# A change to a kernel

A Trainium2 kernel in raw Bass for eight cores. Each change is traced through the code before it is run; then its result is given, and at the end why.

## The inputs

From the reference program:

~~~python
D_MODEL = 2048
BATCH = 8
SEQ = 2048
DEPTH = 4
CHUNK = 64
QBLK = 128
EPS = 1e-6
A_HEADS = 8
A_NOPE = 128
A_ROPE = 64
A_VDIM = 128
A_QLORA = 512
A_KVLORA = 256
ROPE_THETA = 10000.0
B_HEADS = 8
B_HDIM = 128
B_PREV = 8
B_BAND = (B_PREV + 1) * CHUNK
REL_CLIP = 128
SG_WIDTH = D_MODEL
SG_GROUPS = 8
SG_LEN = 128
A_WIDTH = A_HEADS * A_VDIM
B_WIDTH = B_HEADS * B_HDIM
AB_WIDTH = A_WIDTH + B_WIDTH
AB_IN = A_QLORA + A_KVLORA + A_ROPE + 3 * B_WIDTH + AB_WIDTH
N_EVEN = (DEPTH + 1) // 2
N_ODD = DEPTH // 2
kernel_name = "hybrid_mla_bandattn_gmlp_sandwich_adaln"
def setup_inputs(seed: int = 0) -> dict:
    key = jax.random.key(seed)
    ks = jax.random.split(key, 20)
    f32 = jnp.float32
    nrm = lambda k, shp, s: jax.random.normal(k, shp, f32) * s
    return {
        "x": nrm(ks[0], (BATCH, SEQ, D_MODEL), 1.0),
        "c": nrm(ks[1], (BATCH, D_MODEL), 1.0),
        "w_mod": nrm(ks[2], (DEPTH, D_MODEL, 3 * D_MODEL), 0.5 * D_MODEL ** -0.5),
        "b_mod": nrm(ks[3], (DEPTH, 3 * D_MODEL), 0.01),
        "g_pre": 1.0 + nrm(ks[4], (DEPTH, D_MODEL), 0.05),
        "g_post": 1.0 + nrm(ks[5], (DEPTH, D_MODEL), 0.05),
        "ab_w_in": nrm(ks[6], (N_EVEN, D_MODEL, AB_IN), D_MODEL ** -0.5),
        "a_g_q": 1.0 + nrm(ks[7], (N_EVEN, A_QLORA), 0.05),
        "a_w_uq": nrm(ks[8], (N_EVEN, A_QLORA, A_HEADS * (A_NOPE + A_ROPE)), A_QLORA ** -0.5),
        "a_g_kv": 1.0 + nrm(ks[9], (N_EVEN, A_KVLORA), 0.05),
        "a_w_ukv": nrm(ks[10], (N_EVEN, A_KVLORA, A_HEADS * (A_NOPE + A_VDIM)), A_KVLORA ** -0.5),
        "b_rel_bias": nrm(ks[11], (N_EVEN, B_HEADS, 2 * REL_CLIP + 1), 0.5),
        "ab_w_out": nrm(ks[12], (N_EVEN, AB_WIDTH, D_MODEL), AB_WIDTH ** -0.5),
        "sg_w_in": nrm(ks[13], (N_ODD, D_MODEL, 3 * SG_WIDTH), D_MODEL ** -0.5),
        "sg_ln_g": 1.0 + nrm(ks[14], (N_ODD, SG_WIDTH), 0.05),
        "sg_ln_b": nrm(ks[15], (N_ODD, SG_WIDTH), 0.01),
        "sg_w_s": nrm(ks[16], (N_ODD, SG_GROUPS, SG_LEN, SG_LEN), 0.5 * SG_LEN ** -0.5),
        "sg_b_s": 1.0 + nrm(ks[17], (N_ODD, SG_GROUPS, SG_LEN), 0.05),
        "sg_w_out": nrm(ks[18], (N_ODD, SG_WIDTH, D_MODEL), SG_WIDTH ** -0.5),
    }
~~~

## The kernel

This version passes the check below. Parts that the changes do not touch are left out, as marked.

~~~python
import numpy as np
from contextlib import ExitStack
import concourse.bass as bass
import concourse.mybir as mybir
from concourse.bass_utils import run_bass_kernel_spmd
F32 = mybir.dt.float32
BF16 = mybir.dt.bfloat16
AF = mybir.ActivationFunctionType
ALU = mybir.AluOpType
AX = mybir.AxisListType
S = 2048
D = 2048
# ... lines 13 to 15 left out
class Sema:
# ... lines 17 to 22 left out
    def up(self, key, by=1):
        self.n += by
        self.values[key] = self.n
        return by
    def also(self, key):
        self.values[key] = self.n
    def at(self, key):
        return self.values.get(key, 0) if self.first else self.values[key]
class Engine:
    def __init__(self, e):
        self.e = e
        self.seen = {}
    def wait_ge(self, sema, key, less=0):
        v = sema.at(key) - less
        if v > self.seen.get(sema.name, 0):
            self.seen[sema.name] = v
            self.e.wait_ge(sema.h, v)
class Banks:
# ... lines 41 to 46 left out
    def put(self, b, key):
        old = self.held.get(b)
        self.held[b] = key
        self.of[key] = b
        if old is None or self.first:
            return self.sema["mm"], "start"
        return self.sema[self.out[old]], ("out", old)
    def at(self, key):
        return self.of.get(key, 0) if self.first else self.of[key]
    def taken(self, key, sema):
        self.out[key] = sema.name
        sema.also(("out", key))
class Slabs:
    def __init__(self):
        self.held = {}
    def put(self, buf, key):
        old = self.held.get(buf)
        self.held[buf] = key
        return "start" if old is None else ("done", old)
# ... lines 66 to 85 left out
IN_SLABS = (("bq0", "bq", 0, 832), ("bq1", "bq", 4, 1344), ("bk0", "bk", 0, 1856), ("bk1", "bk", 4, 2368),
# ... lines 87 to 107 left out
def attn_items():
    items = []
    for p in range(8):
        for g in range(4):
            tiles = []
            if p < 4:
                for kt in range(4 * g + 4):
                    c0 = 0 if kt < 4 * g else (kt - 4 * g) * 128
                    tiles.append((p, g, kt, c0, 512 - c0, 8 if kt >= 4 * g else -1))
            else:
                for u in range(8):
                    if 4 * g - 4 + u >= 0:
                        c0 = 0 if u < 4 else 128 * (u - 4)
                        tiles.append((p, g, 4 * g - 4 + u, c0, 128 * (u + 1) if u < 4 else 512 - c0, u))
            for k, tile in enumerate(tiles):
                items.append(tile + (k == len(tiles) - 1, k == len(tiles) - 1 and g == 3))
# ... lines 124 to 159 stand in the diff
            6: (32768, None, 36864, 40960, 45056, 49184), 7: (61472, None, 24576, 28672, 65568, 70784)}
def program(tables):
    nc = bass.Bass("TRN2", target_bir_lowering=False)
# ... lines 163 to 206 left out
    with es:
        def sb(name, shape, dt):
            return es.enter_context(nc.sbuf_tensor(name, list(shape), dt))
        A = sb("A", [128, 16 * 2048], BF16)
        A3 = A[:].rearrange("p (k t) -> p k t", t=2048)
        AR = sb("AR", [128, 142 * 512], BF16)
        WB = [AR[:, 8192 * i:8192 * (i + 1)] for i in range(4)]
        V2 = AR[:, 32768:40960]
        V3 = AR[:, 40960:49152]
        SL = [AR[:, 32768 + 4096 * i:32768 + 4096 * (i + 1)] for i in range(8)]
        HB = [AR[:, 65536 + 2048 * i:65536 + 2048 * (i + 1)] for i in range(2)]
        bn = AR[:, 69632:70656].bitcast(F32)
        PS = es.enter_context(nc.psum_tensor("PS", [128, 4096], F32))
        identb = sb("identb", [128, 128], BF16)
        onesb = sb("onesb", [128, 128], BF16)
        onesf = sb("onesf", [128, 128], F32)
        ccol_t = sb("ccol_t", [128, 16], F32)
# ... lines 224 to 229 stand in the diff
        csF = sb("csF", [128, 16], F32)
        est = AR[:, 70656:70720].bitcast(F32)
        recb = AR[:, 70720:70768].bitcast(F32)
# ... lines 233 to 238 left out
        def bank(b):
            return PS[:, b * 512:(b + 1) * 512]
# ... lines 241 to 260 left out
        def pair(p, what, n=4096):
            c = PAIR_BUF[p][("q", "qr", "k", "g", "v", "b").index(what)]
            return AR[:, c:c + n]
        def hq(p):
            return pair(p, "q").rearrange("p (h t) -> p h t", t=2048)
        def hqr(p):
            return pair(p, "qr").rearrange("p (h t) -> p h t", t=2048)
        def hk(p):
            return pair(p, "k").rearrange("p (h t) -> p h t", t=2048)
        def hv(p):
            return pair(p, "v", 4128).rearrange("p (t h c) -> p t h c", h=2, c=129)
        def hg(p):
            return pair(p, "g").rearrange("p (t h c) -> p t h c", h=2, c=128)
# ... lines 274 to 280 stand in the diff
            return AR[:, c:c + 1024].rearrange("p (t h c) -> p t h c", h=2, c=128)
# ... lines 282 to 294 stand in the diff
        bsr = H32(11)
        bsrow = H32(12)[0:1, :]
        def sgb(k):
# ... lines 298 to 304 left out
        mm = sema("mm")
        mm.values["start"] = 0
        act_done = sema("act_done")
        dve_done = sema("dve_done")
        pool_done = sema("pool_done")
# ... lines 310 to 323 left out
        ld_pair = [{n: sema("ld_%s%d" % (n, p)) for n in ("q", "qr", "k", "v", "g", "b")} for p in range(2)]
# ... lines 325 to 328 left out
        banks = Banks(tables, semas)
# ... lines 330 to 346 left out
        def pe_program(e):
# ... lines 348 to 361 left out
            def transposes(n, t):
                pe.wait_ge(pool_done, ("h", n, t))
                for q in range(2):
                    pe.wait_ge(*banks.put(6 + q, ("tr", n, t, q)))
                    tp = bank(6 + q).bitcast(BF16)
                    for j in range(8):
                        fc = 8 * q + j
                        ins = e.transpose(tp[:, j * 128:(j + 1) * 128], HB[t % 2][:, fc * 128:(fc + 1) * 128], identb[:])
                    ins.then_inc(mm.h, mm.up(("tr", n, t, q)))
# ... lines 371 to 375 left out
            def out_stage(l):
                for u, (t, cg) in enumerate(OUT_UNITS):
# ... lines 378 to 384 left out
                    else:
                        pe.wait_ge(pool_done, ("sp", l, t, 3))
                    pe.wait_ge(*banks.put(b, key))
                    for kc in range(16):
                        ins = e.matmul(bank(b), A3[:, kc, t * 128:(t + 1) * 128], wv[:, kc, :], start=kc == 0, stop=kc == 15)
                    ins.then_inc(mm.h, mm.up(key))
# ... lines 391 to 398 left out
            def fm_block(key, nkc, lhs, rhs):
                b0 = nfm()
                for tg in range(4):
                    pe.wait_ge(*banks.put(b0 + tg, key + (tg,)))
# ... lines 403 to 434 left out
            def lowrank_units(l, t):
                pe.wait_ge(act_done, ("hT", l - 1, t))
                for name, n in (("q", 512), ("kv", 384)):
# ... lines 438 to 444 left out
                    pe.wait_ge(*banks.put(b, key))
                    for kc in range(16):
                        ins = e.matmul(bank(b)[:, 0:n], A3[:, kc, t * 128:(t + 1) * 128], wv[:, kc, :], start=kc == 0, stop=kc == 15)
                    ins.then_inc(mm.h, mm.up(key))
# ... lines 449 to 451 left out
            def lowrank_turn(l, t):
# ... lines 453 to 456 left out
                pe.wait_ge(*banks.put(b, key))
                tp = bank(b).bitcast(BF16)
                for j in range(7):
                    ins = e.transpose(tp[:, j * 128:(j + 1) * 128], tq(t)[:, j * 128:(j + 1) * 128], identb[:])
                ins.then_inc(mm.h, mm.up(key))
# ... lines 462 to 477 left out
            def even_projection(l):
# ... lines 479 to 487 left out
                for i in range(32):
# ... lines 489 to 491 left out
                    pe.wait_ge(*banks.put(b, key))
                    for kc in range(2):
                        ins = e.matmul(bank(b), cn[:, 4 + kc, t * 128:(t + 1) * 128], wkv4[:, kc, 4 * half:4 * half + 4, 128:256],
                                       start=kc == 0, stop=kc == 1)
                    ins.then_inc(mm.h, mm.up(key))
# ... lines 497 to 506 left out
                for s in range(40):
                    name, fam, blk0, c0 = IN_SLABS[s // 4]
# ... lines 509 to 516 left out
                    else:
                        for t in range(4 * (s % 4), 4 * (s % 4) + 4):
                            b = nb()
                            key = (fam, l, 16 * blk0 + t)
                            pe.wait_ge(*banks.put(b, key))
                            for kc in range(16):
                                ins = e.matmul(bank(b), A3[:, kc, t * 128:(t + 1) * 128], wv[:, kc, :], start=kc == 0, stop=kc == 15)
                            ins.then_inc(mm.h, mm.up(key))
                    if s % 4 == 3:
                        mm.also(("done", w))
            def attention(l):
                opened = {}
                for step in range(STEPS):
                    if step < len(ITEMS):
                        p, g, kt, c0, N, u, last, final = ITEMS[step]
                        q0 = g * 512 + c0
                        for k in range(SCORE_AT[step][1]):
                            pe.wait_ge(*banks.put(SCORE_AT[step][0] + k, ("s", l, step, k)))
                        ld = ld_pair[p % 2]
                        pe.wait_ge(ld["q"], (l, p))
                        pe.wait_ge(ld["k"], (l, p))
                        for h in range(2):
                            ins = e.matmul(sbank(step)[:, h, 0:N], hk(p)[:, h, kt * 128:(kt + 1) * 128], hq(p)[:, h, q0:q0 + N],
                                           start=True, stop=p >= 4)
                        if p < 4:
                            pe.wait_ge(ld["qr"], (l, p))
                            for h in range(2):
# ... lines 544 to 567 stand in the diff
                            mm.also(("obd", l, p, g, closes(ITEMS[it])))
# ... lines 569 to 578 stand in the diff
                        ins.then_inc(mm.h, mm.up(("ytr", l, p, g)))
            def odd_projection(l):
                tick = 0
                k = 0
                for fc in range(16):
                    cg, cb = fc // 4, fc % 4
                    for it in fc_units(fc):
                        if it is None:
                            continue
                        kind, tg = it
# ... lines 589 to 594 left out
                        pe.wait_ge(*banks.put(b, key))
                        for kc in range(16):
                            ins = e.matmul(bank(b), wv[:, kc, cb * 128:(cb + 1) * 128], A3[:, kc, tg * 512:(tg + 1) * 512],
                                           start=kc == 0, stop=kc == 15)
                        ins.then_inc(mm.h, mm.up(key))
# ... lines 600 to 611 left out
            def spatial_turn(l):
                pe.wait_ge(dve_done, ("wsmask", l))
                for half in range(2):
                    b = b6()
                    key = ("wsT", l, half)
                    pe.wait_ge(*banks.put(b, key))
                    for j in range(4):
                        ins = e.matmul(bank(b)[:, j * 128:(j + 1) * 128], wsb[:, half * 4 + j, :], identb[:], start=True, stop=True)
                    ins.then_inc(mm.h, mm.up(key))
                pe.wait_ge(ld_bs, l)
                for half in range(2):
                    b = b6()
                    key = ("bsr", l, half)
                    pe.wait_ge(*banks.put(b, key))
                    e.matmul(bank(b), onesf[0:1, :], bsrow[0:1, half * 512:(half + 1) * 512], start=True, stop=True
                             ).then_inc(mm.h, mm.up(key))
            def spatial_sums(l):
                for half in range(2):
# ... lines 630 to 632 left out
                    pe.wait_ge(*banks.put(b, key))
                    for j in range(4):
                        ins = e.matmul(bank(b)[:, j * 128:(j + 1) * 128], onesb[:], wsT[:, half * 4 + j, :], start=True, stop=True)
                    ins.then_inc(mm.h, mm.up(key))
            def spatial(l, n, q):
# ... lines 638 to 640 left out
                pe.wait_ge(*banks.put(b, ("spm", l, n, q)))
                for j in range(4):
                    fc = 4 * q + j
                    ins = e.matmul(bank(b)[:, j * 128:(j + 1) * 128], vn[:, fc * 128:(fc + 1) * 128], wsT[:, fc // 2, :],
                                   start=True, stop=True)
                ins.then_inc(mm.h, mm.up(("spm", l, n, q)))
            def odd_values(l):
                for u in range(64):
# ... lines 649 to 658 left out
                    pe.wait_ge(*banks.put(b, key))
                    for kc in range(16):
                        ins = e.matmul(bank(b), A3[:, kc, t * 128:(t + 1) * 128], wv[:, kc, :], start=kc == 0, stop=kc == 15)
                    ins.then_inc(mm.h, mm.up(key))
# ... lines 663 to 677 left out
        def act_program(e):
# ... lines 679 to 800 left out
            def take_values(key):
                if not on_dve(key, key[2]):
# ... lines 803 to 806 left out
                    e.activation(out=vst(s)[:, :, 0:128], in_=bank(banks.at(key)).rearrange("p (h c) -> p h c", c=128), func=AF.Copy
                                 ).then_inc(act_done.h, act_done.up(("e", key)))
                    banks.taken(key, act_done)
            def attention(l):
# ... lines 811 to 822 stand in the diff
                        banks.taken(("s", l, it, k), act_done)
            def odd_projection(l):
                tick = 0
                k = 0
                for fc in range(16):
                    for it in fc_units(fc):
                        if it is None:
                            continue
                        kind, tg = it
                        if kind == "g":
# ... lines 833 to 836 left out
                            else:
                                act.wait_ge(pool_done, ("h", l - 1, 15))
# ... lines 839 to 844 left out
            def odd_values(l):
                for t in range(16):
# ... lines 847 to 855 left out
                    for cg in range(4):
                        key = ("v", l, t, cg)
                        e.activation(out=H(14 + t % 2)[:, cg * 512:(cg + 1) * 512], in_=bank(banks.at(key)), func=AF.Identity,
                                     bias=bn[:, c + 28:c + 29], scale=bn[:, c + 27:c + 28]
# ... lines 860 to 871 left out
        def dve_program(e):
# ... lines 873 to 887 left out
            def out_stage(l):
                for u, (t, cg) in enumerate(OUT_UNITS):
# ... lines 890 to 894 left out
                    if l + 1 < DEPTH and t >= 2:
                        dve.wait_ge(pool_done, ("h", l, t - 2))
# ... lines 897 to 963 left out
            def mod_finish(stage, j):
# ... lines 965 to 968 left out
                for c in range(4):
                    key = ("mod", l, kind, c)
                    dve.wait_ge(mm, ("mod", l, kind, 3))
                    e.tensor_tensor(acc[:, c * 512:(c + 1) * 512], bank(banks.at(key))[0:1, :], mblock(stage, i)[0:1, c * 512:(c + 1) * 512],
                                    ALU.add).then_inc(dve_done.h, dve_done.up(("mk", stage, j, 16)))
# ... lines 974 to 982 left out
                else:
                    e.tensor_tensor(acc, acc, mblock(stage, i + 1)[0:1, :], ALU.mult).then_inc(dve_done.h, dve_done.up(("mk", stage, j, 17)))
                dve_done.also(("row", l, kind))
            def lowrank(l, t):
# ... lines 987 to 993 left out
                e.tensor_tensor(rot, kv[:, 256:384], cst(t), ALU.mult).then_inc(dve_done.h, dve_done.up(("erot", l, t)))
# ... lines 995 to 1002 left out
            def lowrank_take(l, t):
                i = l // 2
                key = ("etr", l, t)
                tp = bank(banks.at(key)).bitcast(BF16)
                dve.wait_ge(mm, key)
                if l > 0:
                    dve.wait_ge(pool_done, ("h", l - 1, 15))
# ... lines 1010 to 1014 left out
                e.tensor_copy(KR[:, t * 128:(t + 1) * 128], tp[:, 768:896]).then_inc(dve_done.h, dve_done.up(("kr", l, t)))
# ... lines 1016 to 1034 left out
            def even_projection(l):
                wv1 = wview(("kv", l), 16, 384)
                dve.wait_ge(w_sema(("kv", l)), ("kv", l))
                e.tensor_scalar(wv1[:, :, 320:352], wv1[:, :, 288:320], -1.0, None, ALU.mult).then_inc(dve_done.h, dve_done.up(("kvrot", l)))
# ... lines 1039 to 1064 left out
                e.tensor_scalar(wq4[:, :, :, 192:224], wq4[:, :, :, 160:192], -1.0, None, ALU.mult).then_inc(dve_done.h, dve_done.up(("uqrot", l)))
# ... lines 1066 to 1070 left out
                for s in range(40):
                    name, fam, blk0, c0 = IN_SLABS[s // 4]
                    if even_final(l, s) is not None:
# ... lines 1074 to 1076 left out
                    elif fam == "bv":
                        for t in range(4 * (s % 4), 4 * (s % 4) + 4):
                            take_values(("bv", l, 16 * blk0 + t))
                    for i in even_slot(l, s):
# ... lines 1081 to 1132 stand in the diff
                i = l // 2
                tick = 0
                k = 0
                def product(fc, tg, k):
# ... lines 1137 to 1147 left out
                def between(k):
# ... lines 1149 to 1164 left out
                    if k == 9:
                        dve.wait_ge(dve_done, ("bsr", l, 1))
                        dve.wait_ge(st_x[1], (l - 1, 13))
                        for half in range(2):
                            key = ("wss", l, half)
                            dve.wait_ge(mm, key)
                            for fc2 in range(8 * half, 8 * half + 8):
                                g = fc2 // 2
                                e.scalar_tensor_tensor(Ev[:, fc2, :], bank(banks.at(key))[:, (g % 4) * 128:(g % 4 + 1) * 128],
                                                       lnb_t[:, i * 16 + fc2:i * 16 + fc2 + 1], bsr[:, g * 128:(g + 1) * 128],
                                                       ALU.mult, ALU.add).then_inc(dve_done.h, dve_done.up(("Ev", l)))
# ... lines 1176 to 1198 left out
            def spatial(l, n, q):
# ... lines 1200 to 1205 left out
                if n > 0 or q >= 2:
                    dve.wait_ge(pool_done, ("sp", l, n, q - 2) if q >= 2 else ("sp", l, n - 1, q + 2))
# ... lines 1208 to 1213 left out
            def odd_values(l):
                for u in range(64):
# ... lines 1216 to 1221 left out
                    e.bn_stats(bn[:, c + cg * 6:c + cg * 6 + 6], bank(banks.at(key))).then_inc(dve_done.h, dve_done.up(("bn", l, t, cg)))
                    if cg == 3:
# ... lines 1224 to 1228 left out
                        e.scalar_tensor_tensor(bn[:, c + 28:c + 29], bn[:, c + 24:c + 25], -1.0, bn[:, c + 27:c + 28], ALU.mult, ALU.mult
                                               ).then_inc(dve_done.h, dve_done.up(("vshift", l, t)))
                    if t > 0:
                        spatial(l, t - 1, cg)
# ... lines 1233 to 1238 stand in the diff
            for k in range(16, 32):
                mod_step(-1, k)
                if k in (21, 25):
# ... lines 1242 to 1250 left out
        def pool_program(e):
            pool = Engine(e)
            slabs = Slabs()
            def slab(key):
                kind, l = key[0], key[1]
                i = l // 2
                b = SLAB[key]
                pool.wait_ge(mm, slabs.put(b, key))
                def load(src, nkc, ncols, width=None):
                    view = WB[b][:, 0:nkc * (width or ncols)].rearrange("p (k c) -> p k c", c=width or ncols)
                    e.dma_start(out=view[:, :, 0:ncols], in_=src.rearrange("(k p) c -> p k c", p=128)
                                ).then_inc(ld_w[b].h, ld_w[b].up(key, 16))
                if kind == "q":
                    load(ab_w_in[i][:, 0:512], 16, 512)
                elif kind == "kv":
                    load(ab_w_in[i][:, 512:832], 16, 320, 384)
                elif kind == "ukv":
                    load(a_w_ukv[i], 2, 2048)
                elif kind == "uq":
                    wq4 = WB[b].rearrange("p (k h c) -> p k h c", k=4, c=256)
                    for kc in range(4):
                        e.dma_start(out=wq4[:, kc, :, 0:192], in_=a_w_uq[i, kc * 128:(kc + 1) * 128, :].rearrange("p (h c) -> p h c", c=192)
                                    ).then_inc(ld_w[b].h, ld_w[b].up(key, 16))
                elif kind == "out":
                    cg = key[2]
                    load((ab_w_out if l % 2 == 0 else sg_w_out)[i][:, cg * 512:(cg + 1) * 512], 16, 512)
                elif kind in ("u", "g", "v"):
                    c0 = {"u": 0, "v": 2048, "g": 4096}[kind] + key[2] * 512
                    load(sg_w_in[i][:, c0:c0 + 512], 16, 512)
                else:
                    c0 = [col for name, fam, blk0, col in IN_SLABS if name == kind][0]
                    load(ab_w_in[i][:, c0:c0 + 512], 16, 512)
            def shifted(n, t):
# ... lines 1284 to 1291 left out
                e.tensor_tensor(HB[t % 2], ybuf(n, t), Fs(7), ALU.add).then_inc(pool_done.h, pool_done.up(("h", n, t)))
# ... lines 1293 to 1325 left out
            def even_projection(l):
                for k in range(3):
                    slab((IN_SLABS[k][0], l))
                pool.wait_ge(mm, ("done", ("uq", l)))
                slab((IN_SLABS[3][0], l))
                for s in range(-1, 40):
                    for i in even_slot(l, s + 1):
                        mod_block(l, i)
                    if s % 4 == 2 and s // 4 + 4 < 10:
# ... lines 1335 to 1377 stand in the diff
                pool.wait_ge(dve_done, ("y2", l - 1, 14))
                pool.wait_ge(act_done, ("x2", l - 1, 14))
                pool.wait_ge(st_x[2], (l - 1, 14))
# ... lines 1381 to 1385 left out
                for k in range(64):
                    if odd_step(l, k) is not None and odd_step(l, k) + 3 < blocks:
# ... lines 1388 to 1402 left out
            def spatial(l, n, q):
# ... lines 1404 to 1406 left out
                e.tensor_tensor(A3[:, 4 * q:4 * q + 4, n * 128:(n + 1) * 128], tmp, ugb(n)[:, 4 * q:4 * q + 4, :], ALU.mult
                                ).then_inc(pool_done.h, pool_done.up(("sp", l, n, q)))
# ... lines 1409 to 1415 left out
            pool.wait_ge(pool_done, ("h", -1, 14))
# ... lines 1417 to 1430 left out
        def sp_program(e):
# ... lines 1432 to 1437 left out
            def rep(j, m, n):
                l, kind = m // 3, m % 3
                sp.wait_ge(st_row, (l, kind))
                e.dma_start(out=Fs(j), in_=MROW[m:m + 1, :].broadcast_to([128, D])).then_inc(ld_rep[j].h, ld_rep[j].up(n, 16))
# ... lines 1442 to 1458 left out
            def store_values(key, dst, t, half):
                s = eslot(key)
                done = dve_done if on_dve(key, key[2]) else act_done
                sp.wait_ge(done, ("e", key))
                c = AR[:, 65536 + 516 * s:65536 + 516 * s + 516]
                e.dma_start(out=dst[t * 128:(t + 1) * 128, half * 516:(half + 1) * 516], in_=c).then_inc(st_v[s].h, st_v[s].up(key, 16))
            def even_projection(l):
# ... lines 1466 to 1471 left out
                else:
                    sp.wait_ge(pool_done, ("h", -1, 13))
# ... lines 1474 to 1481 left out
                for s in range(40):
                    name, fam, blk0, c0 = IN_SLABS[s // 4]
# ... lines 1484 to 1502 left out
            def pair_loads(l, p):
                ld = ld_pair[p % 2]
                h = 2 * p if p < 4 else 2 * p - 8
                names = ("qn", "kn", "va") if p < 4 else ("bq", "bk", "bv")
# ... lines 1507 to 1513 stand in the diff
                    sp.wait_ge(dve_done, ("e", ("qr", l, 7, 3)))
                else:
                    sp.wait_ge(mm, ("done", ("gt2", l)))
                if p == 7:
                    sp.wait_ge(mm, ("done", ("gt3", l)))
                if p >= 4:
                    e.dma_start(out=bt(p)[:, :, 0:256], in_=tb4[l // 2, h:h + 2].rearrange("h p c -> p h c")
                                ).then_inc(ld["b"].h, ld["b"].up((l, p), 16))
                    e.dma_start(out=bt(p)[:, :, 256:384], in_=tb3[l // 2, h:h + 2].rearrange("h p c -> p h c")
# ... lines 1523 to 1543 left out
                e.dma_start(out=hg(p).rearrange("p t h c -> p t (h c)"), in_=GT[:, p * 256:(p + 1) * 256].rearrange("(t p) c -> p t c", p=128)
                            ).then_inc(ld["g"].h, ld["g"].up((l, p), 16))
            def attention(l):
                for p in range(2, 8):
                    pair_loads(l, p)
# ... lines 1549 to 1557 stand in the diff
                        rep(6, l * 3 + 4, l)
                        rep(7, l * 3 + 3, l)
                else:
                    sp.wait_ge(mm, ("v", l, 15, 2))
# ... lines 1562 to 1564 left out
                    sp.wait_ge(pool_done, ("sp", l, 15, 3))
# ... lines 1566 to 1581 left out
            def load_ug(l, n):
                if n >= 2:
                    sp.wait_ge(pool_done, ("sp", l, n - 2, 3))
# ... lines 1585 to 1608 left out
            for t in range(3, 16):
                sp.wait_ge(pool_done, ("h", -1, t - 3))
# ... lines 1611 to 1704 left out
~~~

## The check

Each version is built for the chip and then run in the instruction-level simulator with its race detector on. The run must end, and the outputs must be finite and agree with the reference within bounds. A version can fail by a data race, a semaphore race, a deadlock, NaN or inf, wrong values, a read of memory that it has not written, or a refusal by the build. The simulator fills memory that was never written with NaN and refuses most reads of bytes that still belong to an earlier tile.

## Change 1, to the kernel above

~~~diff
--- before.py
+++ after.py
@@ -124,36 +124,55 @@
     return items
 ITEMS = attn_items()
 PAIR_AT = [[it[0] for it in ITEMS].index(p) for p in range(8)]
+BAND = PAIR_AT[4]
 LA = 3
+LA_BAND = 4
 TURN = 3
 def score_banks():
     at = []
     side = 1
     for p, g, kt, c0, N, u, last, final in ITEMS:
-        if p < 4:
-            side = 1 - side
-            at.append((4 + 2 * side, 2))
+        if u == 0:
+            at.append((4 + 2 * side + 1, 1))
             continue
-        if (g == 0 and u == 4) or u == 0:
-            side = 1 - side
-        a = 4 + 2 * side
-        b = 10 - a
-        if g == 0:
-            at.append({4: (a, 2), 5: (b, 2), 6: (a, 1), 7: (a + 1, 1)}[u])
-        else:
-            at.append({0: (a, 1), 1: (a + 1, 1), 2: (b, 2), 3: (a, 2), 4: (b, 2), 5: (a, 2), 6: (b, 1), 7: (b + 1, 1)}[u])
-            if u == 7:
-                side = 1 - side
+        side = 1 - side
+        at.append((4 + 2 * side, 1 if u in (1, 6, 7) else 2))
     return at
 SCORE_AT = score_banks()
 def closes(item):
-    kt, g = item[2], item[1]
+    p, g, kt = item[0:3]
     d = kt - 4 * g
+    if p >= 4:
+        return d if d >= 0 else None
     return d - 1 if d >= 1 else None
+def values_at(step):
+    if 0 <= step - LA < BAND:
+        return step - LA
+    return step - LA_BAND if BAND <= step - LA_BAND < len(ITEMS) else None
+def turns():
+    at = {}
+    where = {(it[0], it[1], it[5]): k for k, it in enumerate(ITEMS)}
+    for k, (p, g, kt, c0, N, u, last, final) in enumerate(ITEMS):
+        if not last:
+            continue
+        if p < 3 or p == 3 and g < 3:
+            at[k + LA + TURN] = (p, g, 3)
+        elif g == 3 and p < 7:
+            s = where[(p + 1, 1, 6)]
+            at[s] = (p, g, SCORE_AT[s][0] + 1)
+        elif p == 7 and g >= 2:
+            s = k + LA_BAND + TURN + 2
+            at[s] = (p, g, 4 + 2 * (g - 2))
+        else:
+            s = where[(p, g + 2, 1)] if g < 2 else where[(p + 1, 1, 1)]
+            if g == 2:
+                s = where[(p + 1, 1, 1)]
+            at[s] = (p, g, SCORE_AT[s][0] + 1)
+    return at
+TURNS = turns()
 def turned_at(step):
-    j = step - LA - TURN
-    return ITEMS[j][0:2] if 0 <= j < len(ITEMS) and ITEMS[j][6] else None
-STEPS = len(ITEMS) + LA + TURN
+    return TURNS.get(step)
+STEPS = max(TURNS) + 1
 PAIR_BUF = {0: (32768, 36864, 40960, 45056, 49152, None), 1: (0, 61472, 4096, 65568, 8192, None),
             2: (32768, 36864, 40960, 45056, 49152, None), 3: (0, 61472, 4096, 65568, 8192, None),
             4: (32768, None, 36864, 40960, 45056, 49184), 5: (0, None, 4096, 65568, 8192, 12320),
@@ -224,6 +243,7 @@
         gq_t = sb("gq_t", [128, 8], F32)
         gkv_t = sb("gkv_t", [128, 4], F32)
         crep_t = sb("crep_t", [128, 16], F32)
+        nrep_t = sb("nrep_t", [128, 16], F32)
         lng_t = sb("lng_t", [128, 32], F32)
         lnb_t = sb("lnb_t", [128, 32], F32)
         st = sb("st", [128, 60], F32)
@@ -274,7 +294,8 @@
         def bt(p):
             return pair(p, "b", 1536).bitcast(F32).rearrange("p (h c) -> p h c", c=384)
         def pt(it):
-            c = 55328 + 1024 * (it % 4)
+            k = it % 4 if it < BAND else (it - BAND) % 6
+            c = 55328 + 1024 * k if k < 4 else 50720 + 1024 * (k - 4)
             return AR[:, c:c + 1024].rearrange("p (h q) -> p h q", q=512)
         def ytok(g):
             c = 59424 + 1024 * (g % 2)
@@ -282,13 +303,14 @@
         def sbank(it):
             b, n = SCORE_AT[it]
             return PS[:, 512 * b:512 * (b + n)].rearrange("p (h q) -> p h q", h=2)
-        def ynf(p):
-            c = 30208 if p < 4 else 53280
-            return AR[:, c:c + 2048].bitcast(F32).rearrange("p (r c) -> p r c", c=128)
         def regions(ob):
             return bank(ob)[:, 0:387].rearrange("p (r c) -> p r c", c=129)
-        def obank(r):
-            return r // 3
+        def obank(p, r):
+            return divmod(r, 3) if p < 4 else divmod(r, 2)
+        def heads(p, ob):
+            return range(3 * ob, min(3 * ob + 3, 8)) if p < 4 else range(2 * ob, 2 * ob + 2)
+        def yclosed(p):
+            return 2 if p < 4 else 3
         Ev = Fs(4).rearrange("p (c i) -> p c i", i=128)
         wsT = H(10)[:, 0:1024].rearrange("p (g i) -> p g i", i=128)
         wsb = H(10)[:, 1024:2048].rearrange("p (g j) -> p g j", j=128)
@@ -544,24 +566,28 @@
                                 ins = e.matmul(sbank(step)[:, h, 0:N], KR[:, kt * 128:(kt + 1) * 128], hqr(p)[:, h, q0:q0 + N],
                                                start=False, stop=True)
                         ins.then_inc(mm.h, mm.up(("s", l, step)))
-                    if LA <= step < len(ITEMS) + LA:
-                        it = step - LA
+                    it = values_at(step)
+                    if it is not None:
                         p, g, kt, c0, N, u, last, final = ITEMS[it]
                         if u == 8 or 0 <= u < 4:
                             pe.wait_ge(pool_done, ("mask", l, it))
-                        else:
+                        if u in (3, 5, 7):
+                            pe.wait_ge(dve_done, ("bias", l, it))
+                        if u in (4, 6):
+                            pe.wait_ge(pool_done, ("bias", l, it))
+                        if u < 0:
                             pe.wait_ge(act_done, ("p", l, it))
                         pe.wait_ge(ld_pair[p % 2]["v"], (l, p))
                         for qt in range(c0 // 128, (c0 + N) // 128):
                             for h in range(2):
                                 r = 2 * qt + h
-                                ob = obank(r)
+                                ob, k = obank(p, r)
                                 fresh = opened.get(ob) != (p, g)
                                 if fresh:
                                     pe.wait_ge(*banks.put(ob, ("ob", l, p, g, ob)))
                                     opened[ob] = (p, g)
                                 c = qt * 128 - c0
-                                ins = e.matmul(regions(ob)[:, r % 3, :], pt(it)[:, h, c:c + 128], hv(p)[:, kt, h, :],
+                                ins = e.matmul(regions(ob)[:, k, :], pt(it)[:, h, c:c + 128], hv(p)[:, kt, h, :],
                                                start=fresh, stop=kt == 4 * g + qt, skip_group_check=True)
                         ins.then_inc(mm.h, mm.up(("pv", l, it)))
                         if closes(ITEMS[it]) is not None:
@@ -569,10 +595,10 @@
                         if final:
                             mm.also(("pair", l, p))
                     if turned_at(step) is not None:
-                        p, g = turned_at(step)
-                        pe.wait_ge(pool_done, ("yg", l, p, g, 2))
-                        pe.wait_ge(*banks.put(3, ("ytr", l, p, g)))
-                        tp = bank(3).bitcast(BF16)
+                        p, g, b = turned_at(step)
+                        pe.wait_ge(dve_done, ("yg", l, p, g, yclosed(p)))
+                        pe.wait_ge(*banks.put(b, ("ytr", l, p, g)))
+                        tp = bank(b).bitcast(BF16)
                         for h in range(2):
                             for qt in range(4):
                                 ins = e.transpose(tp[:, (4 * h + qt) * 128:(4 * h + qt + 1) * 128], ytok(g)[:, qt, h, :], identb[:])
@@ -811,12 +837,20 @@
                 for s in range(4):
                     act.wait_ge(st_e[s], ("gt", l, 60 + s))
                 for it, (p, g, kt, c0, N, u, last, final) in enumerate(ITEMS):
+                    p2 = ITEMS[min(it + 4, len(ITEMS) - 1)][0]
+                    if p2 >= 4 and PAIR_AT[p2] == it + 4:
+                        act.wait_ge(ld_pair[p2 % 2]["b"], (l, p2))
+                        act.wait_ge(dve_done, "negrep")
+                        for h in range(2):
+                            c = l // 2 * 8 + 2 * (p2 - 4) + h
+                            e.activation(out=bt(p2)[:, h, :], in_=bt(p2)[:, h, :], func=AF.Exp, bias=nrep_t[:, c:c + 1]
+                                         ).then_inc(act_done.h, act_done.up(("bt", l, p2)))
                     scale = (192.0 ** -0.5) if p < 4 else (128.0 ** -0.5)
                     act.wait_ge(mm, ("s", l, it))
-                    if u in (3, 4, 5, 6, 7):
-                        act.wait_ge(dve_done, ("bias", l, it))
-                    if it >= 4:
-                        act.wait_ge(mm, ("pv", l, it - 4))
+                    if it >= BAND + 6:
+                        act.wait_ge(mm, ("pv", l, it - 6))
+                    elif it >= 4:
+                        act.wait_ge(mm, ("pv", l, it - 4 if it < BAND + 4 else BAND - 1))
                     e.activation(out=pt(it)[:, :, 0:N], in_=sbank(it)[:, :, 0:N], func=AF.Exp, scale=scale
                                  ).then_inc(act_done.h, act_done.up(("p", l, it)))
                     for k in range(SCORE_AT[it][1]):
@@ -1081,52 +1115,42 @@
                         mod_step(l, i)
             def attention(l):
                 for step in range(STEPS):
-                    p2 = ITEMS[min(step + 4, len(ITEMS) - 1)][0]
-                    if p2 >= 4 and PAIR_AT[p2] == step + 4:
-                        dve.wait_ge(ld_pair[p2 % 2]["b"], (l, p2))
-                        for h in range(2):
-                            c = l // 2 * 8 + 2 * (p2 - 4) + h
-                            e.tensor_scalar(bt(p2)[:, h, :], bt(p2)[:, h, :], crep_t[:, c:c + 1], 128.0 ** 0.5, ALU.subtract, ALU.mult
-                                            ).then_inc(dve_done.h, dve_done.up(("bt", l, p2)))
-                    if step < len(ITEMS):
-                        p, g, kt, c0, N, u, last, final = ITEMS[step]
-                        if 3 <= u < 8:
+                    it = step - 1
+                    if 0 <= it < len(ITEMS):
+                        p, g, kt, c0, N, u, last, final = ITEMS[it]
+                        if u in (3, 5, 7):
                             nb_, b0 = (min(256, N), 0) if u >= 4 else (128, 256)
-                            dve.wait_ge(mm, ("s", l, step))
-                            dve.wait_ge(dve_done, ("bt", l, p))
-                            e.tensor_tensor(sbank(step)[:, :, 0:nb_], sbank(step)[:, :, 0:nb_], bt(p)[:, :, b0:b0 + nb_], ALU.add
-                                            ).then_inc(dve_done.h, dve_done.up(("bias", l, step)))
-                            if final:
-                                dve_done.also(("biases", l, p))
-                    if LA <= step < len(ITEMS) + LA:
-                        item = ITEMS[step - LA]
+                            dve.wait_ge(act_done, ("p", l, it))
+                            e.tensor_tensor(pt(it)[:, :, 0:nb_], pt(it)[:, :, 0:nb_], bt(p)[:, :, b0:b0 + nb_], ALU.mult
+                                            ).then_inc(dve_done.h, dve_done.up(("bias", l, it)))
+                    if values_at(step) is not None:
+                        item = ITEMS[values_at(step)]
                         p, g = item[0:2]
                         ob = closes(item)
                         if ob is not None:
-                            n = 3 if ob < 2 else 2
-                            c = 12 * (g % 2) + 4 * ob
+                            n = len(heads(p, ob))
+                            c = 12 * (g % 2) + 3 * ob
+                            dve.wait_ge(ld_pair[p % 2]["g"], (l, p))
+                            if g >= 2:
+                                dve.wait_ge(mm, ("ytr", l, p, g - 2))
+                            elif p > 0:
+                                dve.wait_ge(mm, ("ytr", l, p - 1, g + 2))
                             dve.wait_ge(mm, ("obd", l, p, g, ob))
                             e.reciprocal(recb[:, c:c + n].unsqueeze(2), regions(ob)[:, 0:n, 128:129]
                                          ).then_inc(dve_done.h, dve_done.up(("yrec", l, p, g, ob)))
                             dve.wait_ge(dve_done, ("yrec", l, p, g, ob))
-                            if g >= 1:
-                                dve.wait_ge(pool_done, ("yg", l, p, g - 1, ob))
-                            elif p > 0:
-                                dve.wait_ge(pool_done, ("yg", l, p - 1, 3, ob))
-                            else:
-                                dve.wait_ge(mm, ("done", ("gt3", l)))
-                            if p == 4 and g == 0:
-                                dve.wait_ge(mm, ("pair", l, 3))
-                            e.tensor_tensor(ynf(p)[:, 3 * ob:3 * ob + n, :], regions(ob)[:, 0:n, 0:128],
-                                            recb[:, c:c + n].unsqueeze(2).broadcast_to([128, n, 128]), ALU.mult
-                                            ).then_inc(dve_done.h, dve_done.up(("yn", l, p, g, ob)))
+                            for k in range(n):
+                                qt, h = divmod(heads(p, ob)[k], 2)
+                                e.scalar_tensor_tensor(ytok(g)[:, qt, h, :], regions(ob)[:, k, 0:128], recb[:, c + k:c + k + 1],
+                                                       hg(p)[:, 4 * g + qt, h, :], ALU.mult, ALU.mult
+                                                       ).then_inc(dve_done.h, dve_done.up(("yg", l, p, g, ob)))
                             banks.taken(("ob", l, p, g, ob), dve_done)
                     if turned_at(step) is not None:
-                        p, g = turned_at(step)
+                        p, g, b = turned_at(step)
                         key = ("ytr", l, p, g)
                         dve.wait_ge(mm, key)
                         e.tensor_copy(A3[:, 2 * p:2 * p + 2, g * 512:(g + 1) * 512],
-                                      bank(3).bitcast(BF16).rearrange("p (h q) -> p h q", q=512)
+                                      bank(b).bitcast(BF16).rearrange("p (h q) -> p h q", q=512)
                                       ).then_inc(dve_done.h, dve_done.up(("y", l, p, g)))
                         banks.taken(key, dve_done)
             def odd_projection(l):
@@ -1233,6 +1257,7 @@
             e.memset(onesb[:], 1.0).then_inc(dve_done.h, dve_done.up("consts"))
             e.memset(onesf[:], 1.0).then_inc(dve_done.h, dve_done.up("consts"))
             dve.wait_ge(ld_const, "all")
+            e.tensor_scalar(nrep_t[:], crep_t[:], -1.0, None, ALU.mult).then_inc(dve_done.h, dve_done.up("negrep"))
             for k in range(16):
                 mod_step(-1, k)
             start_scale()
@@ -1335,43 +1360,32 @@
                         slab((IN_SLABS[s // 4 + 4][0], l))
             def attention(l):
                 slab(("out", l, 0))
-                prev = None
-                for step in range(len(ITEMS) + LA):
-                    if step < len(ITEMS):
-                        p, g, kt, c0, N, u, last, final = ITEMS[step]
-                        if (u == 8 or 0 <= u < 4) and prev is not None:
-                            pool.wait_ge(pool_done, prev)
-                            prev = None
-                        if u == 8:
-                            pool.wait_ge(act_done, ("p", l, step))
-                            e.memset(pt(step)[64:128, :, 0:64], 0.0).then_inc(pool_done.h, pool_done.up(("mask", l, step)))
-                            mask = ("mask", l, step)
-                        elif 0 <= u < 4:
-                            pool.wait_ge(act_done, ("p", l, step))
-                            e.memset(pt(step)[0:64, :, N - 64:N], 0.0).then_inc(pool_done.h, pool_done.up(("mask", l, step)))
-                            mask = ("mask", l, step)
-                        if p == 6 and g == 2 and last:
-                            pool.wait_ge(mm, ("pair", l, 5))
-                            pool.wait_ge(ld_pair[1]["g"], (l, 7))
-                            slab(("out", l, 1))
-                            slab(("out", l, 2))
-                    if step >= LA and closes(ITEMS[step - LA]) is not None:
-                        p, g = ITEMS[step - LA][0:2]
-                        ob = closes(ITEMS[step - LA])
-                        r0, r1 = 3 * ob, min(3 * ob + 3, 8)
-                        prev = ("yg", l, p, g, ob)
+                mask = bias = None
+                for step, (p, g, kt, c0, N, u, last, final) in enumerate(ITEMS):
+                    if (u == 8 or 0 <= u < 4) and bias is not None:
+                        pool.wait_ge(pool_done, bias)
+                        bias = None
+                    if u == 8:
+                        mask = ("mask", l, step)
+                        pool.wait_ge(act_done, ("p", l, step))
+                        e.memset(pt(step)[64:128, :, 0:64], 0.0).then_inc(pool_done.h, pool_done.up(mask))
+                    elif 0 <= u < 4:
+                        mask = ("mask", l, step)
+                        pool.wait_ge(act_done, ("p", l, step))
+                        e.memset(pt(step)[0:64, :, N - 64:N], 0.0).then_inc(pool_done.h, pool_done.up(mask))
+                    elif u in (4, 6):
+                        bias = ("bias", l, step)
                         pool.wait_ge(pool_done, mask)
-                        pool.wait_ge(dve_done, ("yn", l, p, g, ob))
-                        pool.wait_ge(ld_pair[p % 2]["g"], (l, p))
-                        if g >= 2:
-                            pool.wait_ge(mm, ("ytr", l, p, g - 2))
-                        elif p > 0:
-                            pool.wait_ge(mm, ("ytr", l, p - 1, g + 2))
-                        e.tensor_tensor(ytok(g).rearrange("p t h c -> p (t h) c")[:, r0:r1, :], ynf(p)[:, r0:r1, :],
-                                        hg(p).rearrange("p t h c -> p (t h) c")[:, 8 * g + r0:8 * g + r1, :], ALU.mult
-                                        ).then_inc(pool_done.h, pool_done.up(("yg", l, p, g, ob)))
+                        pool.wait_ge(act_done, ("p", l, step))
+                        e.tensor_tensor(pt(step)[:, :, 0:256], pt(step)[:, :, 0:256], bt(p)[:, :, 0:256], ALU.mult
+                                        ).then_inc(pool_done.h, pool_done.up(bias))
+                    if p == 6 and g == 2 and last:
+                        pool.wait_ge(mm, ("pair", l, 5))
+                        pool.wait_ge(ld_pair[1]["g"], (l, 7))
+                        slab(("out", l, 1))
+                        slab(("out", l, 2))
                 pool.wait_ge(mm, ("pair", l, 7))
-                pool.wait_ge(pool_done, ("yg", l, 7, 3, 2))
+                pool.wait_ge(dve_done, ("yg", l, 7, 3, 3))
                 slab(("out", l, 3))
             def odd_projection(l):
                 pool.wait_ge(pool_done, ("h", l - 1, 15))
@@ -1507,7 +1521,7 @@
                 src_q, src_k, src_v = (QN, KN, VA) if p < 4 else (BQ, BK, BV)
                 if p >= 2:
                     sp.wait_ge(mm, ("pair", l, p - 2))
-                    sp.wait_ge(pool_done, ("yg", l, p - 2, 3, 2))
+                    sp.wait_ge(dve_done, ("yg", l, p - 2, 3, yclosed(p - 2)))
                 elif p == 0:
                     sp.wait_ge(st_row, MODS[l][-1])
                     sp.wait_ge(mm, ("done", ("uq", l)))
@@ -1549,9 +1563,10 @@
             def out_stage(l):
                 if l % 2 == 0:
                     sp.wait_ge(mm, ("pair", l, 6))
-                    sp.wait_ge(pool_done, ("yg", l, 6, 3, 2))
+                    sp.wait_ge(dve_done, ("yg", l, 6, 3, 3))
                     rep(0, l * 3 + 2, l)
                     load_x(l, 0)
+                    sp.wait_ge(mm, ("pair", l, 7))
                     load_x(l, 1)
                     sp.wait_ge(dve_done, ("y", l, 7, 3))
                     if l + 1 < DEPTH:
~~~

### Trace

1. The diff, in order.
 - Schedule tables: `score_banks` alternates bank pairs 4/5 and 6/7, `closes` returns d for band pairs, and `values_at` uses a lag of 4 from `BAND`. `turns` moves band transposes to chosen steps and spare score banks.
 - Memory: new `nrep_t` [128,16]; `pt` gets six slots in the band; `ynf` goes; `obank` puts two regions per bank in banks 0-3 for p >= 4.
 - PE: waits on mask and bias by u, and the turn bank comes from the table.
 - ACT: exponentiates `bt` in place, drops the bias wait, and has new `pt` reuse waits.
 - DVE: multiplies `pt` by `bt` for u = 3, 5, 7, and forms `ytok` directly.
 - Pool: multiplies for u = 4, 6, and loses the `yg` work.
 - SP: `yg` waits move to `dve_done`, and `load_x(l, 1)` waits for pair 7.

2. Score banks. Pairs 0-3 have 4·(4+8+12+16) = 160 items, so `BAND` = 160. For g = 0, u = 4, 5, 6, 7 take a(2), b(2), a(1), b(1). For g >= 1, u = 0 keeps the side and takes b+1. Then u = 1 takes a(1), u = 2 b(2), u = 3 a(2), u = 4 b(2), u = 5 a(2), u = 6 b(1), u = 7 a(1). One-bank items need two heads of N <= 256: N is 128, 256, 256, 128 for u = 0, 1, 6, 7. All fit. Each head is one `start=True, stop=True` matmul, so a cleared bank loses no sum.

3. Do turns land on a free bank? For u = 1 or 6 only the first bank of the pair is used, and `SCORE_AT[s][0] + 1` is the other. `banks.put` makes PE wait for the last holder's reader. The next two-bank score there waits for the DVE copy through `banks.taken(key, dve_done)`. Keys are distinct: (p,0) at (p,2,1), (p,1) at (p,3,1), (p,2) at (p+1,1,1), (p,3) at (p+1,1,6). For p = 7, g = 2 gives len(ITEMS), bank 4; g = 3 gives len+8, bank 6. `STEPS` = len+9 covers both.

4. Value lag. Steps 3 to 162 give items 0 to 159, step 163 gives none, and step 164 gives item 160. No item is skipped or repeated; the last comes at len+3.

5. `pt` slots. 160 % 4 = 0, so items 160-163 take slots 0-3, previously used by 156-159, and ACT waits `it - 4`. Items 164, 165 use 50720-52768, inside pair 2's v (49152-53280); they wait for value product 159, later than every pair-2 read. From 166 the wait is `it - 6`, which is the period. `bt` of pairs 4 and 6 ends at 49184+1536 = 50720, touching but not overlapping.

6. The arithmetic. The old score was s + (bt - crep)·sqrt(128), scaled by 128^-0.5. The new one is exp(s·scale)·exp(bt - crep), the same weight. `nrep_t` is -crep, written after `ld_const`, and ACT waits "negrep". The multiplied columns match the old ones: u = 3 uses 0:128 with bt 256:384; u = 5, 7 use min(256, N); u = 4, 6 have N = 512, 256, so 0:256 fits.

7. Can PE read `pt` before the multiply? u = 3 waits for mask and DVE bias; 5, 7 for DVE; 4, 6 for Pool; 0-2 and 8 for the mask; u < 0 for ACT. At u = 3 the mask covers 448:512 and the multiply 0:128, disjoint. `bt` is covered because DVE and Pool wait for ("p", l, it), a later `act_done` count from the same ACT queue, which the Trainium skill's tensor-engine page calls strict FIFO.

8. `bt` reloading. SP loads pair p's buffer after ("pair", l, p-2). Both multipliers precede the last value product through PE's waits, so the buffer is free.

9. Output banks in the band. r = 2qt+h gives bank qt, region h. Query tile qt stops at kt = 4g+qt, and `closes` returns d = qt. Item u = 4+d starts at c0 = 128d, so later items do not touch a closed bank. With `start=fresh` only on h = 0, head 1 finds cleared bits and overwrites, as the skill's PSUM page describes for groups on disjoint columns. Bank 3's earlier transposes hand over through `banks.put`.

10. Does moving `ytok` to DVE create a cycle? The tight place is DVE at step (p,1,0), closing (p,0,0), which waits ("ytr", l, p-1, 2), issued by PE one step later at (p,1,1). PE there first needs a score bank, released by ACT, which waits on no blocked DVE work. It then needs product (p,0,5), whose DVE multiply ran at DVE step (p,0,6), and whose banks were opened at (p,1,0) after DVE closed (p-1,3) at (p,0,4) to (p,0,7). The transpose needs ("yg", l, p-1, 2, 3), done at (p-1,3,3). All lie behind DVE's position, so the chain is acyclic. At (p,2,0) the wait for ytr(p-1,3) is met by PE's earlier step (p,1,6). For p = 4 the waits fall on the same steps or earlier.

11. Removed waits. The `("done", ("gt3", l))` wait guarded `ynf` at 30208. `ytok` writes now wait for "obd", a later `mm` count than the projection's. The mul reads `recb` after its "yrec" wait. The largest `recb` use is 12+9+2 = 23 of 24 floats. DVE now waits for `ld_pair["g"]` itself.

12. Legality. `scalar_tensor_tensor` has one PSUM input, an SBUF scalar and an SBUF second tensor. Pool's multiply is SBUF only. ACT's exp is SBUF fp32 in place.

13. Pool. TT after memset waits mask, and memset after TT waits bias. u = 4 then u = 6 are two TTs on different slots with no data dependency. `slab(("out", l, 1))` over pair 5's area follows ("pair", l, 5), which covers the `bt` reads.

14. SP. `load_x(l, 1)` gains a pair-7 wait, which suits bytes shared with the new `pt` slots; the buffer definition is left out. hg reuse is covered by `yg` on `dve_done`, index 2 for p < 4 and 3 afterwards.

15. Space. A (65536 B) plus AR (145408 B) is 210944. The printed small tensors, in declared order, are 256+256+512+64+32+16+64+64+128+128+240+64 = 1824 B with `nrep_t`. That makes 212768 of about 212992. Lines 233-238 are left out, so the total cannot be formed. The printed part fits.

16. Removed names "bt" (DVE), "biases", "yn" and Pool's "yg" have no remaining printed use.

17. No fault was found. The riskiest access is DVE's write to `ytok(0)` at (p,1,0), closed by `dve.wait_ge(mm, ("ytr", l, p - 1, g + 2))`, which step 10 shows can be met. The remaining doubt is SBUF space and the unseen buffer map. The forecast is a pass.

Verdict before the run: it passes the check (chance of passing: 83 in 100).

### Result

The version passed the check. It also gave the right result on a Trainium2 chip.

## Why change 1 passed

A near version failed with a data race:

~~~text
RaceCondition: Serialization hazard (Pool instruction with Q7 core 0 writing SBUF partitions 64-79 then Pool instruction with Q7 core 4 writing SBUF partitions 64-79): the earlier instruction is Pool instruction #189 and engine Pool is only synchronized with Pool instructions through #186 when the current instruction issues; two Q7 cores both reading, or both writing, the same 16 SBUF partitions at the same time can corrupt data and hang the Pool engine (seen on trn2 hardware). Make the Pool engine wait for the earlier instruction's completion before it issues the current one.
Earlier instruction:
[cut]
~~~

From that version to this one:

~~~diff
--- before.py
+++ after.py
@@ -1361,15 +1361,23 @@
             def attention(l):
                 slab(("out", l, 0))
+                mask = bias = None
                 for step, (p, g, kt, c0, N, u, last, final) in enumerate(ITEMS):
+                    if (u == 8 or 0 <= u < 4) and bias is not None:
+                        pool.wait_ge(pool_done, bias)
+                        bias = None
                     if u == 8:
+                        mask = ("mask", l, step)
                         pool.wait_ge(act_done, ("p", l, step))
-                        e.memset(pt(step)[64:128, :, 0:64], 0.0).then_inc(pool_done.h, pool_done.up(("mask", l, step)))
+                        e.memset(pt(step)[64:128, :, 0:64], 0.0).then_inc(pool_done.h, pool_done.up(mask))
                     elif 0 <= u < 4:
+                        mask = ("mask", l, step)
                         pool.wait_ge(act_done, ("p", l, step))
-                        e.memset(pt(step)[0:64, :, N - 64:N], 0.0).then_inc(pool_done.h, pool_done.up(("mask", l, step)))
+                        e.memset(pt(step)[0:64, :, N - 64:N], 0.0).then_inc(pool_done.h, pool_done.up(mask))
                     elif u in (4, 6):
+                        bias = ("bias", l, step)
+                        pool.wait_ge(pool_done, mask)
                         pool.wait_ge(act_done, ("p", l, step))
                         e.tensor_tensor(pt(step)[:, :, 0:256], pt(step)[:, :, 0:256], bt(p)[:, :, 0:256], ALU.mult
-                                        ).then_inc(pool_done.h, pool_done.up(("bias", l, step)))
+                                        ).then_inc(pool_done.h, pool_done.up(bias))
                     if p == 6 and g == 2 and last:
                         pool.wait_ge(mm, ("pair", l, 5))
~~~

The riskiest place is the Pool queue in attention, which mixes memsets and multiplies whose operands start at different partitions. By the settled map, cores count from the operand's start. In `pt(step)[64:128, :, 0:64]` core 0 writes partitions 64-79. In the multiply over `pt(step)[:, :, 0:256]`, which starts at partition 0, core 4 writes those same partitions.

The near version's message names exactly that: core 0, then core 4, both writing partitions 64-79, with Pool synchronized only through #186 when #189 was the earlier instruction. The message does not print the operands, but the order of `ITEMS` gives the pair: every `u == 8` item is in pairs 0-3, and pair 4 opens with u = 4, so item 159's memset is followed directly by item 160's multiply. The counts fit. That multiply waits for `("p", l, 160)`, whose exponential waits for value product 156, which waited for item 156's mask; the memsets of items 157, 158 and 159 stay unordered, as #187 to #189 do after #186. Different `pt` slots do not help, because the rule is about cores sharing partitions, not bytes.

The passing version closes it with `pool.wait_ge(pool_done, mask)` before each multiply. In the other direction, `pool.wait_ge(pool_done, bias)` comes before the next memset; that direction would matter if a memset starting at 64 followed, but in `attention` every memset after a multiply is a band memset `[0:64]`, which starts at 0. Two multiplies in a row both start at 0, so the cores match.

The old kernel ordered its Pool multiply and memsets through `prev` and `mask` in the same way. The deciding rule comes from the message and the settled core map.

The trace in hindsight. The forecast was right, but step 13, which covers the decisive place, gives an incomplete reason. "u = 4 then u = 6 are two TTs on different slots with no data dependency": that alone does not make the pair safe; both also start at partition 0, so each core keeps its partitions. Different slots did not save the near version's memset and multiply. The step does name both waits, without saying what they prevent.

Step 5 says that items 164 and 165 "use 50720-52768, inside pair 2's v (49152-53280)"; 49152+4128 = 53280 agrees. Step 15 rested on left-out lines for the total, and step 14 for the x buffer; the pass settles both doubts for the simulator, and the chip run gave the right result.

To carry over. When Pool work changes so that memsets on part of the partitions alternate with full-partition operations, check that each change of start partition has a wait on the earlier Pool instruction's completion, even when the bytes differ.
